# A change to a kernel

A Trainium2 kernel in Tile for eight cores. Each change is traced through the code before it is run; then its result is given, and at the end why.

## The inputs

From the reference program:

~~~python
D_MODEL = 1024
BATCH = 1
SEQ = 256
DEPTH = 2
D_RNN = D_MODEL
N_LRU_BLOCKS = 8
LRU_BLOCK = D_RNN // N_LRU_BLOCKS
CONV_WIDTH = 4
CONV_PAD_LEFT = 1
LRU_C = 8.0
HEAD_DIM = 64
HEADS_PER_GROUP = 4
WINDOWS = (128, 512, 2048)
DILATIONS = (1, 4, 16)
N_GROUPS = len(WINDOWS)
N_ATT_HEADS = N_GROUPS * HEADS_PER_GROUP
ATT_WIDTH = N_ATT_HEADS * HEAD_DIM
ATT_OUT = HEADS_PER_GROUP * HEAD_DIM
ROT_DIM = HEAD_DIM // 4
ROPE_THETA = 500000.0
BAND_BLOCK = 64
N_BRANCHES = 2
IN_WIDTH = 2 * D_RNN + 3 * ATT_WIDTH + N_BRANCHES * D_MODEL
D_FF = 2816
N_EXPERTS = 8
TOP_K = 2
D_EXPERT = 3584
N_DENSE = (DEPTH + 1) // 2
N_MOE = DEPTH // 2
RMS_EPS = 1e-6
kernel_name = "hybrid_rglru_dilated_attn_moe_encoder"
_drawn_inputs = setup_float32
def setup_float32(seed: int = 0) -> dict:
    key = jax.random.key(0)
    ks = jax.random.split(key, 24)
    f32 = jnp.float32
    def nrm(k, shape, fan_in):
        return jax.random.normal(k, shape, f32) * (fan_in ** -0.5)
    u = jax.random.uniform(ks[10], (DEPTH, 2, D_RNN), f32, 0.9, 0.999)
    a0 = u ** (1.0 / LRU_C)
    lru_lambda = jnp.log(a0) - jnp.log1p(-a0)
    return {
        "x": jax.random.normal(ks[0], (BATCH, SEQ, D_MODEL), f32),
        "norm_mix_g": 1.0 + 0.02 * jax.random.normal(ks[1], (DEPTH, D_MODEL), f32),
        "w_in": nrm(ks[2], (DEPTH, D_MODEL, IN_WIDTH), D_MODEL),
        "conv_w": nrm(ks[3], (DEPTH, CONV_WIDTH, D_RNN), CONV_WIDTH),
        "conv_b": 0.02 * jax.random.normal(ks[4], (DEPTH, D_RNN), f32),
        "w_rgate": nrm(ks[5], (DEPTH, 2, N_LRU_BLOCKS, LRU_BLOCK, LRU_BLOCK), LRU_BLOCK),
        "b_rgate": 0.02 * jax.random.normal(ks[6], (DEPTH, 2, D_RNN), f32),
        "w_igate": nrm(ks[7], (DEPTH, 2, N_LRU_BLOCKS, LRU_BLOCK, LRU_BLOCK), LRU_BLOCK),
        "b_igate": 0.02 * jax.random.normal(ks[8], (DEPTH, 2, D_RNN), f32),
        "lru_lambda": lru_lambda,
        "w_proj_lru": nrm(ks[11], (DEPTH, D_RNN, D_MODEL), D_RNN),
        "w_proj_att": nrm(ks[12], (DEPTH, ATT_OUT, D_MODEL), ATT_OUT),
        "w_out": nrm(ks[13], (DEPTH, D_MODEL, D_MODEL), D_MODEL),
        "norm_ffn_g": 1.0 + 0.02 * jax.random.normal(ks[14], (DEPTH, D_MODEL), f32),
        "w_dense_gate": nrm(ks[15], (N_DENSE, D_MODEL, D_FF), D_MODEL),
        "w_dense_up": nrm(ks[16], (N_DENSE, D_MODEL, D_FF), D_MODEL),
        "w_dense_down": nrm(ks[17], (N_DENSE, D_FF, D_MODEL), D_FF),
        "w_router": nrm(ks[18], (N_MOE, D_MODEL, N_EXPERTS), D_MODEL),
        "w_exp_gate": nrm(ks[19], (N_MOE, N_EXPERTS, D_MODEL, D_EXPERT), D_MODEL),
        "w_exp_up": nrm(ks[20], (N_MOE, N_EXPERTS, D_MODEL, D_EXPERT), D_MODEL),
        "w_exp_down": nrm(ks[21], (N_MOE, N_EXPERTS, D_EXPERT, D_MODEL), D_EXPERT),
        "final_norm_g": 1.0 + 0.02 * jax.random.normal(ks[22], (D_MODEL,), f32),
    }
def setup_float32(seed=0):
    import zlib
    import numpy as np
    out = dict(_drawn_inputs(seed))
    spreads = {}
    factors = {'b_rgate': 3.326, 'b_igate': 2.945, 'final_norm_g': 2.824}
    for name, (base, spread) in spreads.items():
        noise = np.random.default_rng([zlib.crc32(name.encode()), seed]).standard_normal(out[name].shape)
        drawn = base * np.exp(spread * noise) if base else spread * noise
        out[name] = __import__('jax').numpy.asarray(drawn.astype(out[name].dtype))
    for name, factor in factors.items():
        out[name] = (out[name] * factor).astype(out[name].dtype)
    return out
def setup_inputs():
    return {k: jnp.asarray(v).astype(jnp.bfloat16) for k, v in setup_float32(0).items()}
~~~

## The kernel

This version passes the check below. Parts that the changes do not touch are left out, as marked.

~~~python
import numpy as np
from concourse import mybir
import concourse.bass as bass
BF = mybir.dt.bfloat16
F32 = mybir.dt.float32
I32 = mybir.dt.int32
U32 = mybir.dt.uint32
ACTF = mybir.ActivationFunctionType
ALU = mybir.AluOpType
AX = mybir.AxisListType
G8 = [list(range(8))]
ALL = ("core_a", "core_b", "hbm")
EPS = 1e-6
WINDOW = 4.0
def input_shard_spec():
    return {
        "conv_w": (None, None, ALL),
        "conv_b": (None, ALL),
        "w_rgate": (None, None, ALL, None, None),
        "b_rgate": (None, None, ALL),
        "w_igate": (None, None, ALL, None, None),
        "b_igate": (None, None, ALL),
# ... lines 23 to 35 left out
    }
def _tables():
    pos = np.arange(256, dtype=np.float32)
    inv = (np.float32(500000.0) ** (-np.arange(0, 16, 2, dtype=np.float32) / np.float32(16))).astype(np.float32)
# ... lines 40 to 64 left out
class Arena:
    def __init__(self, pool, start, size):
        self.pool, self.at, self.end = pool, start, start + size
    def tile(self, shape, dt, name):
        n = int(np.prod(shape[1:])) * (2 if dt == BF else 4)
        n = (n + 31) // 32 * 32
        t = self.pool.tile(list(shape), dt, name=name, offset=self.at)
        self.at += n
        assert self.at <= self.end, (name, self.at, self.end)
        return t
def kernel(tc, ins, outs):
# ... lines 76 to 82 left out
    with (
# ... lines 84 to 87 left out
        tc.psum_pool(name="pst", bufs=1) as PST,
        tc.psum_pool(name="psx", bufs=1) as PX,
    ):
        KB = 1024
        mm = nc.tensor.matmul
        order = tc.manual_schedule(
            engines={mybir.EngineType.PE, mybir.EngineType.Activation, mybir.EngineType.DVE}
        )
        spid = nc.sync.partition_id()
        tpid = nc.tensor.partition_id()
        loads = []
        def load(dst, src):
            i = nc.sync.dma_start(out=dst, in_=src)
            seg = 2 * int(dst.shape[-1])
            cost = 2 * int(np.prod(dst.shape)) / 330e3 * max(1.0, 512 / seg)
            flight = cost
            for j in range(len(loads) - 1, -1, -1):
                flight += loads[j][1]
                if flight > WINDOW:
                    tc.add_manual_dep(
# ... lines 108 to 115 left out
        ident = C.tile([128, 128], BF, name="ident")
        identf = C.tile([128, 128], F32, name="identf")
        tab = C.tile([128, 384], BF, name="tab")
        tri, iota = tab[:, 0:128], tab[:, 128:384]
        ones = C.tile([128, 128], BF, name="ones")
        core = C.tile([128, 98], F32, name="core")
        NROW = 24
        prow = C.tile([NROW, 128], BF, name="prow")
        par = C.tile([128, NROW], F32, name="par")
        pay = C.tile([128, 146], F32, name="pay")
        xnG = C.tile([128, 8, 146], F32, name="xnG")
        R0 = Arena(M, 56 * KB, 56 * KB)
        RD = Arena(M, 112 * KB, 56 * KB)
        RX = Arena(M, 168 * KB, 27 * KB)
        def wset(a, l):
            return dict(
                xy=a.tile([128, 8, 2, 128], BF, f"wxy{l}"),
                gg=a.tile([128, 8, 2, 128], BF, f"wgg{l}"),
                q=a.tile([128, 8, 256], BF, f"wq{l}"),
                q0=a.tile([128, 8, 64], BF, f"wq0{l}"),
                gate=a.tile([128, 4, 128], BF, f"wgate{l}"),
                pl=a.tile([128, 8, 128], BF, f"wpl{l}"),
                pa=a.tile([64, 4, 128], BF, f"wpa{l}"),
                o=a.tile([128, 8, 128], BF, f"wo{l}"),
            )
        W0 = wset(R0, 0)
        fg = R0.tile([128, 8, 352], BF, "fg")
        fu = R0.tile([128, 8, 352], BF, "fu")
        fd = R0.tile([128, 3, 1024], BF, "fd")
        def rset(a1, a2, l):
            return dict(
                rx=a1.tile([128, 2, 8, 64], BF, f"rx{l}"),
                att=a1.tile([64, 8, 128], BF, f"attG{l}"),
                xg=a1.tile([128, 8, 130], F32, f"xgG{l}"),
                lru=a2.tile([128, 8, 256], BF, f"lruG{l}"),
                m=a2.tile([128, 8, 256], BF, f"mG{l}"),
            )
        GR0 = rset(R0, R0, 0)
        xT = [R0.tile([128, 256], F32, "xT0")] + [C.tile([128, 256], F32, name=f"xT{i}") for i in range(1, 4)]
        W1 = wset(RX, 1)
        GR1 = rset(RD, RX, 1)
        frx = RD.tile([128, 8, 256], BF, "frx")
        mask = RD.tile([128, 512], BF, "mask")
        mask0, maskd = mask[:, 0:256], mask[:, 256:512].rearrange("p (g f) -> p g f", g=2)
        convd = RD.tile([128, 8, 128], BF, "convd")
        actbase = RD.at
        x = ins["x"][0]
        xn = [M.tile([128, 1024], BF, name=f"xn{t}", offset=t * 2 * KB) for t in range(2)]
        xs = [M.tile([128, 1024], BF, name=f"xs{t}", offset=(5 + 2 * t) * KB) for t in range(2)]
        prow0 = C.tile([8, 128], BF, name="prow0")
        nc.sync.dma_start(out=ident[:], in_=d_id[:, :])
        for t in range(2):
            load(xn[t][:], x[t * 128 : (t + 1) * 128, :])
        nc.sync.dma_start(out=core[:], in_=d_core[bass.ds(spid, 1), :, :].rearrange("o p f -> (o p) f"))
        nc.scalar.dma_start(out=prow0[:], in_=ins["norm_mix_g"][0].rearrange("(k p) -> k p", p=128))
        wr = C.tile([128, 8], BF, name="wr")
        wrf = C.tile([128, 8], F32, name="wrf")
        gfr = C.tile([1, 256], BF, name="gfr")
        def small_loads():
            sd = nc.sync.dma_start
            sd(out=gfr[:, 128:256], in_=ins["norm_mix_g"][1:2, bass.ds(spid * 128, 128)])
            sd(out=wr[:], in_=ins["w_router"][0])
        def load_w(W, l):
            w = ins["w_in"][l].rearrange("(k p) f -> p k f", p=128)
            H = (slice(0, 4), slice(4, 8))
# ... lines 181 to 219 left out
        ed = ins["w_exp_down"][0, 0].rearrange("(k p) f -> p k f", p=128)
        def load_gu(src, dst):
            for qt in range(8):
                for k in range(8):
                    c = slice(qt * 448, qt * 448 + 448)
                    load(dst[:, k, c], src[:, k, c])
        with order:
            mhalf = C.tile([128, 2], F32, name="mhalf")
            nc.vector.memset(mhalf[:], -0.5)
            warm = C.tile([128, 1], F32, name="warm")
            epst = C.tile([128, 1], F32, name="epst")
            nc.vector.memset(epst[:], 1024 * EPS)
            two = C.tile([128, 1], F32, name="two")
            nc.vector.memset(two[:], 2.0)
            nc.scalar.preload_act_table_set("natural_log_exp_and_others")
            def rsqrt(o, i):
                nc.vector.tensor_scalar(o, i, 1024 * EPS, None, ALU.add)
                nc.gpsimd.tensor_tensor(o, o, mhalf[:, 0 : o.shape[-1]], ALU.pow)
            nc.vector.memset(ones[:], 1.0)
            def keep_warm(n):
                ps = PA.tile([128, 512], F32, name="pa")
                for _ in range(n):
                    mm(ps[:], lhsT=ones[:], rhs=ones[:].unsqueeze(1).to_broadcast([128, 4, 128]), start=True, stop=True)
            keep_warm(4)
            A = Arena(M, actbase, 168 * KB - actbase)
            hT = A.tile([128, 8, 256], BF, "hT")
            act_after_hn = A.at
            rr = C.tile([128, 8], F32, name="rr")
            pp0 = PST.tile([128, 1024], BF, name="tp")
            nc.tensor.transpose(pp0[:, 0:8], prow0[:], ident[0:8, 0:8])
            gm0 = C.tile([128, 8], F32, name="gm0")
            nc.vector.tensor_scalar(gm0[:], pp0[:, 0:8], 32.0, None, ALU.mult)
# ... lines 252 to 254 left out
            for t in range(2):
                pt = PA.tile([128, 512], F32, name="pa")[:].bitcast(BF)
                for k in range(8):
                    nc.tensor.transpose(pt[:, k * 128 : (k + 1) * 128], xn[t][:, k * 128 : (k + 1) * 128], ident[:])
                nc.vector.tensor_tensor(
                    hT[:, 0:6, t * 128 : (t + 1) * 128],
# ... lines 261 to 268 left out
            rsqrt(rr[:, 2:4], rr[:, 0:2])
            def conv_diag(l):
                for j in range(4 * l, 4 * l + 4):
                    nc.gpsimd.tensor_scalar(convd[:, j, :], ident[:], par[:, j : j + 1], None, ALU.mult)
            g32 = C.tile([128, 3], F32, name="g32")
            hb = C.tile([128, 8], F32, name="hb")
            sp = C.tile([128, 3, 4], F32, name="sp")
            sp4 = C.tile([128, 4], F32, name="sp4")
            gfin = C.tile([128, 128], F32, name="gfin")
            def params_a():
                pp = PST.tile([128, 1024], BF, name="tp")
                nc.tensor.transpose(pp[:, 0:NROW], prow[:], ident[0:NROW, 0:NROW])
                nc.vector.tensor_copy(par[:], pp[:, 0:NROW])
                conv_diag(0)
            def params_b():
                nc.vector.tensor_scalar(hb[:], par[:, 10:18], 0.5, None, ALU.mult)
                lam = par[:, 18:22]
                nc.scalar.activation(out=sp[:, 0, :], in_=lam, func=ACTF.Abs)
                nc.scalar.activation(out=sp[:, 1, :], in_=sp[:, 0, :], func=ACTF.Exp, scale=-1.0)
                nc.scalar.activation(out=sp[:, 1, :], in_=sp[:, 1, :], func=ACTF.Ln, bias=1.0)
                nc.scalar.preload_act_table_set("exp_and_others")
                nc.vector.tensor_scalar(sp[:, 2, :], lam, -1.0, 0.0, ALU.mult, ALU.max)
                nc.vector.tensor_tensor(sp[:, 0, :], sp[:, 1, :], sp[:, 2, :], ALU.add)
                nc.vector.tensor_scalar(sp4[:], sp[:, 0, :], 4.0, None, ALU.mult)
            def late_params():
                nc.vector.tensor_scalar(g32[:, 0:2], par[:, 22:24], 32.0, None, ALU.mult)
                nc.vector.tensor_copy(wrf[:], wr[:])
                nc.vector.tensor_copy(identf[:], ident[:])
                pgf = PX.tile([128, 512], F32, name="px")
                mm(pgf[:, 0:128], lhsT=ones[0:1, :], rhs=gfr[:, 0:128], start=True, stop=True)
                mm(pgf[:, 128:129], lhsT=gfr[:, 128:256], rhs=ones[0:1, 0:1], start=True, stop=True)
                nc.vector.tensor_scalar(g32[:, 2:3], pgf[:, 128:129], 32.0, None, ALU.mult)
                nc.vector.tensor_scalar(gfin[:], pgf[:, 0:128], 32.0, None, ALU.mult)
                conv_diag(1)
                po = PST.tile([128, 1024], BF, name="tp")
                for t in range(2):
                    nc.tensor.transpose(po[:, t * 128 : (t + 1) * 128], xn[t][:, bass.ds(tpid * 128, 128)], ident[:])
                nc.scalar.copy(xT[0][:], po[:, 0:256])
            wg = M.tile([128, 8, 3584], BF, name="wg", offset=0)
            load_gu(eg, wg)
            def rows_to_cols_a(rst, A):
                dg = A.tile([128, 2, 2, 128], BF, "dg")
                for t in range(2):
                    nc.vector.tensor_scalar(dg[:, 0, t, :], ident[:], rst[:, t : t + 1], None, ALU.mult)
                for t in range(2):
                    nc.vector.scalar_tensor_tensor(dg[:, 1, t, :], ident[:], rst[:, t : t + 1], dg[:, 0, t, :], ALU.mult, ALU.subtract)
                return dg
            def rows_to_cols_b(dg):
                pr2 = PX.tile([128, 512], F32, name="px")
                for i in range(2):
                    mm(pr2[:, 0:256], lhsT=ones[:], rhs=dg[:, i, :, :].rearrange("p t f -> p (t f)"), start=i == 0, stop=i == 1)
                return pr2
            def rows_to_cols(rst, A):
                pr2 = rows_to_cols_b(rows_to_cols_a(rst, A))
                rb = A.tile([128, 256], F32, "rb")
                nc.scalar.copy(rb[:], pr2[:, 0:256])
                return rb
            def finish_stats(R, A):
                rs = A.tile([128, 4], F32, "rs")
                nc.vector.tensor_reduce(rs[:, 0:2], R["xg"][:, :, 128:130].rearrange("p r s -> p s r"), axis=AX.X, op=ALU.add)
                rsqrt(rs[:, 2:4], rs[:, 0:2])
                return rs[:, 2:4]
            def mixer(l, W, R, cc, sems, hT, xin, xout, gnext):
                A = Arena(M, act_after_hn, 168 * KB - act_after_hn)
                rst = rr[:, 2:4] if l == 0 else finish_stats(R, A)
                rx = R["rx"]
                snd = A.tile([128, 4, 2, 2, 64], BF, "snd")
                pqs = []
                for t in range(2):
                    pq = PA.tile([128, 512], F32, name="pa")
# ... lines 339 to 345 left out
                rb = A.tile([128, 256], F32, "rb")
# ... lines 347 to 351 left out
                for t in range(2):
# ... lines 353 to 355 left out
                    m1 = A.tile([128, 4, 16], F32, f"m1{t}")
                    m2 = A.tile([128, 4, 2, 8], F32, f"m2{t}")
# ... lines 358 to 370 left out
                px = PA.tile([128, 512], F32, name="pa")
                for k in range(8):
                    mm(px[:, 0:256], lhsT=W["xy"][:, k, 0, :], rhs=hT[:, k, :], start=k == 0, stop=k == 7)
                py = PA.tile([128, 512], F32, name="pa")
                def y_part(ks):
                    for k in ks:
                        mm(py[:, 0:256], lhsT=W["xy"][:, k, 1, :], rhs=hT[:, k, :], start=k == 0, stop=k == 7)
                if l == 1:
                    y_part(range(8))
                p0 = PA.tile([128, 512], F32, name="pa")
                for k in range(8):
                    mm(p0[:, 0:64], lhsT=hT[:, k, bass.ds((tpid % 2) * 128, 128)], rhs=W["q0"][:, k, :], start=k == 0, stop=k == 7)
                ro = A.tile([128, 2], F32, "ro")
# ... lines 384 to 386 left out
                xp = A.tile([128, 264], BF, "xp")
                nc.gpsimd.memset(xp[:, 0:1], 0.0)
                nc.gpsimd.memset(xp[:, 257:264], 0.0)
                nc.vector.tensor_tensor(xp[:, 1:257], px[:, 0:256], rb[:], ALU.mult)
                ge3 = A.tile([128, 256], F32, "ge3")
                if l == 0:
# ... lines 393 to 395 left out
                q0 = A.tile([128, 64], BF, "q0")
                q0s = A.tile([128, 64], F32, "q0s")
                nc.scalar.activation(out=q0s[:], in_=p0[:, 0:64], func=ACTF.Copy, scale=ro[:, 1:2])
                r1 = A.tile([128, 16], F32, "r1")
                r2 = A.tile([128, 2, 8], F32, "r2")
# ... lines 401 to 405 left out
                pc = PA.tile([128, 512], F32, name="pa")
# ... lines 407 to 410 left out
                xc = A.tile([128, 256], BF, "xc")
                xcf = A.tile([128, 256], F32, "xcf")
                nc.scalar.activation(out=xc[:], in_=pc[:, 0:256], func=ACTF.Identity, bias=par[:, 8 + l : 9 + l])
                nc.vector.tensor_scalar(xcf[:], pc[:, 0:256], par[:, 8 + l : 9 + l], None, ALU.add)
                pg = PSS.tile([128, 1024], F32, name="ps")
                for j in range(4):
                    mm(pg[:, j * 256 : (j + 1) * 256], lhsT=W["gate"][:, j, :], rhs=xc[:], start=True, stop=True)
                if l == 0:
                    y_part(range(4, 8))
                tg_at = A.at
                tg = A.tile([128, 4, 256], F32, "tgate")
# ... lines 422 to 426 left out
                ge = A.tile([128, 3, 256], F32, "ge")
# ... lines 428 to 430 left out
                la = A.tile([128, 2, 256], F32, "la")
# ... lines 432 to 436 left out
                av = A.tile([128, 2, 256], F32, "av")
                th = A.tile([128, 2, 256], F32, "th")
                e2 = A.tile([128, 2, 256], F32, "e2")
# ... lines 440 to 444 left out
                pt = PST.tile([128, 1024], BF, name="tp")
                qk = A.tile([128, 6, 128], BF, "qk")
                nc.tensor.transpose(pt[:, 0:128], rx[:, 0, 0:2, :].rearrange("p a d -> p (a d)"), ident[:])
                for t in range(2):
                    nc.tensor.transpose(pt[:, (2 + t) * 128 : (3 + t) * 128], rx[:, t, 3:5, :].rearrange("p a d -> p (a d)"), ident[:])
                    nc.tensor.transpose(pt[0:64, (4 + t) * 128 : (5 + t) * 128], rx[:, t, 2, :], ident[:])
                nc.tensor.transpose(pt[0:64, 128:256], q0[:], ident[:])
                ix = A.tile([128, 2, 256], F32, "ix")
                nc.vector.scalar_tensor_tensor(
# ... lines 454 to 459 left out
                S = PSS.tile([128, 1024], F32, name="ps")
                Sv = S[:, 0:768].rearrange("p (g f) -> p g f", g=3)
                mm(S[:, 0:256], lhsT=ident[:], rhs=mask0, start=True, stop=False, skip_group_check=True)
                mm(S[:, 256:512], lhsT=ident[:], rhs=maskd[:, 0:1, :].to_broadcast([128, 2, 128]), start=False, stop=False, skip_group_check=True)
                mm(S[:, 512:768], lhsT=ident[:], rhs=maskd[:, 1:2, :].to_broadcast([128, 2, 128]), start=True, stop=False)
                mm(Sv[:, 1, :], lhsT=qk[0:64, 0, :], rhs=qk[0:64, 2:4, :].rearrange("p a b -> p (a b)"), start=False, stop=False, skip_group_check=True)
                mm(Sv[:, 2, :], lhsT=qk[64:128, 0, :], rhs=qk[64:128, 2:4, :].rearrange("p a b -> p (a b)"), start=False, stop=True)
                mm(Sv[:, 0, :], lhsT=qk[0:64, 1, :], rhs=qk[0:64, 4:6, :].rearrange("p a b -> p (a b)"), start=False, stop=True, skip_group_check=True)
                tp1 = e2
                nc.vector.scalar_tensor_tensor(tp1[:], e2[:], 1.0, th[:], ALU.add, ALU.mult)
                sm = A.tile([128, 4], F32, "sm")
                nc.vector.tensor_reduce(sm[:, 0:1], S[:, 0:768], axis=AX.X, op=ALU.max, negate=True)
                nc.vector.scalar_tensor_tensor(ge[:, 2, :], ge[:, 1, :], 1.0, ge3[:], ALU.add, ALU.mult)
                P = A.tile([128, 3, 256], BF, "P")
                def root(d):
                    nc.scalar.activation(out=tp1[:, d, :], in_=tp1[:, d, :], func=ACTF.Ln, scale=0.25)
                    nc.scalar.activation(out=tp1[:, d, :], in_=tp1[:, d, :], func=ACTF.Exp, scale=0.5)
                root(0)
                nc.scalar.activation(out=P[:], in_=Sv, func=ACTF.Exp, bias=sm[:, 0:1], accum_out=sm[:, 1:2])
                root(1)
                pgg = PA.tile([128, 512], F32, name="pa")
                for j in range(2):
                    for k in range(8):
                        mm(pgg[:, j * 256 : (j + 1) * 256], lhsT=W["gg"][:, k, j, :], rhs=hT[:, k, :], start=k == 0, stop=k == 7)
                hh = A.tile([128, 2, 256], F32, "hh")
                nc.vector.tensor_tensor(ix[:, 0, :], ix[:, 0, :], tp1[:, 0, :], ALU.mult)
                nc.vector.tensor_tensor_scan(hh[:, 0, :], av[:, 0, :], ix[:, 0, :], 0.0, ALU.mult, ALU.add)
                nc.vector.reciprocal(sm[:, 2:3], sm[:, 1:2])
                dgs = A.tile([128, 128], BF, "dgs")
                nc.vector.tensor_scalar(dgs[:], ident[:], sm[:, 2:3], None, ALU.mult)
                nc.vector.tensor_tensor(ix[:, 1, :], ix[:, 1, :], tp1[:, 1, :], ALU.mult)
                keep_warm(4)
                pt2 = PSS.tile([128, 1024], F32, name="ps")
                for i in range(6):
                    mm(pt2[:, i * 128 : (i + 1) * 128], lhsT=P[:, i // 2, (i % 2) * 128 : (i % 2 + 1) * 128], rhs=dgs[:], start=True, stop=True)
                PT = A.tile([128, 6, 128], BF, "PT")
                nc.scalar.copy(PT[:, 0:4, :].rearrange("p a b -> p (a b)"), pt2[:, 0:512])
                nc.scalar.copy(PT[:, 4:6, :].rearrange("p a b -> p (a b)"), pt2[:, 512:768])
                nc.vector.tensor_tensor_scan(hh[:, 1, ::-1], av[:, 1, ::-1], ix[:, 1, ::-1], 0.0, ALU.mult, ALU.add)
                pat = PA.tile([128, 512], F32, name="pa")
                for i in range(6):
                    mm(pat[0:64, 0:128], lhsT=rx[:, i % 2, 5 + i // 2, :], rhs=PT[:, i, :], start=i == 0, stop=i == 5)
                attb = A.tile([64, 128], BF, "attb")
                nc.scalar.copy(attb[:], pat[0:64, 0:128])
                nc.scalar.preload_act_table_set("exp_and_others")
                nc.vector.tensor_tensor(hh[:, 0, :], hh[:, 0, :], hh[:, 1, :], ALU.add)
                lru = A.tile([128, 256], BF, "lru")
                nc.vector.scalar_tensor_tensor(lru[:], hh[:, 0, :], 0.5, ge[:, 2, :], ALU.mult, ALU.mult)
# ... lines 508 to 511 left out
                if l == 0:
                    late_params()
                keep_warm(10)
                B = Arena(M, tg_at, 8 * KB)
                tb = B.tile([128, 2, 256], F32, "tb")
# ... lines 517 to 520 left out
                xg0 = B.tile([128, 256], F32, "xg0")
                nc.gpsimd.tensor_scalar(xg0[:], xin[:], g32[:, gnext : gnext + 1], None, ALU.mult)
                gh = B.tile([128, 1], F32, "gh")
                nc.gpsimd.tensor_scalar(gh[:], g32[:, gnext : gnext + 1], 0.5, None, ALU.mult)
                pb = PA.tile([128, 512], F32, name="pa")
                for h in range(4):
                    mm(pb[:, 256:512], lhsT=W["pa"][:, h, :], rhs=R["att"][:, 2 * h : 2 * h + 2, :].rearrange("p a b -> p (a b)"), start=h == 0, stop=h == 3)
                pb2 = PA.tile([128, 512], F32, name="pa")
                for k in range(8):
                    mm(pb2[:, 0:256], lhsT=W["pl"][:, k, :], rhs=R["lru"][:, k, :], start=k == 0, stop=k == 7)
                mg = B.tile([128, 2, 256], F32, "mg")
                nc.vector.scalar_tensor_tensor(mg[:, 1, :], tb[:, 1, :], 1.0, pb[:, 256:512], ALU.add, ALU.mult)
                nc.vector.scalar_tensor_tensor(mg[:, 0, :], tb[:, 0, :], 1.0, pb2[:, 0:256], ALU.add, ALU.mult)
                mb = B.tile([128, 256], BF, "mb")
                nc.vector.tensor_tensor(mb[:], mg[:, 0, :], mg[:, 1, :], ALU.add)
                cc.remote_dma_broadcast_einops(R["m"][:], mb[:], remote_sem=sems[3], repeat="R p f -> S p R f")
                cc.wait_inc(sems[3], 16, acquire=[R["m"][:]])
                keep_warm(10)
                pw = PA.tile([128, 512], F32, name="pa")
                for k in range(8):
                    mm(pw[:, 0:256], lhsT=W["o"][:, k, :], rhs=R["m"][:, k, :], start=k == 0, stop=k == 7)
                if l == 0:
                    xg = B.tile([128, 130], F32, "xg")
                    nc.vector.scalar_tensor_tensor(xout[:], pw[:, 0:256], 0.5, xin[:], ALU.mult, ALU.add)
                    nc.vector.scalar_tensor_tensor(xg[:, 0:128].bitcast(BF), pw[:, 0:256], gh[:, 0:1], xg0[:], ALU.mult, ALU.add)
                else:
                    xg = B.tile([128, 256], F32, "xg")
# ... lines 548 to 550 left out
            def gather(xg, xsl, R, cc, sa):
                A = Arena(M, act_after_hn, 168 * KB - act_after_hn)
                sq = A.tile([128, 256], BF, "sq")
                nc.scalar.activation(out=sq[:], in_=xsl[:], func=ACTF.Square)
                pr = PA.tile([128, 512], F32, name="pa")
                for t in range(2):
                    mm(pr[:, t : t + 1], lhsT=sq[:, t * 128 : (t + 1) * 128], rhs=ones[:, 0:1], start=True, stop=True)
                nc.scalar.copy(xg[:, 128:130], pr[:, 0:2])
                cc.remote_dma_broadcast_einops(R["xg"][:], xg[:], remote_sem=sa, repeat="R p f -> S p R f")
                keep_warm(7)
                cc.wait_inc(sa, 16, acquire=[R["xg"][:]])
            shared = [GR0[k][:] for k in GR0] + [GR1[k][:] for k in GR1] + [frx[:], xnG[:]]
            with tc.collective(replica_groups=G8, shared_outs=shared, sems=12) as cc:
# ... lines 564 to 566 left out
                A = Arena(M, act_after_hn + 4 * KB, 164 * KB - act_after_hn)
                hN = GR0["xg"][:].bitcast(BF)[:, :, 0:256]
                fh = A.tile([128, 3, 256], BF, "fh")
                pfs = []
                rb = None
                for m in range(3):
                    n = 128 if m < 2 else 96
                    pf = PA.tile([128, 512], F32, name="pa")
# ... lines 575 to 579 left out
                    zz = A.tile([128, 256], F32, f"fz{m}")
                    tt = A.tile([128, 256], F32, f"ft{m}")
# ... lines 582 to 585 left out
                xg0 = A.tile([128, 256], F32, "fxg0")
                nc.gpsimd.tensor_scalar(xg0[:], xT[1][:], g32[:, 2:3], None, ALU.mult)
                gh = A.tile([128, 1], F32, "fgh")
                nc.gpsimd.tensor_scalar(gh[:], g32[:, 2:3], 0.5, None, ALU.mult)
                fs = A.tile([128, 8, 256], BF, "fsnd")
                pdv = [PX.tile([128, 512], F32, name="px")[:]] + [PA.tile([128, 512], F32, name="pa")[:] for _ in range(3)]
                for ms in ((0, 1), (2,)):
                    for j in range(4):
                        pd = pdv[j]
                        for jj in range(2):
                            for m in ms:
                                n = 128 if m < 2 else 96
                                mm(
# ... lines 599 to 602 left out
                                    stop=m == 2,
                                    skip_group_check=True,
                                )
                        if ms[0]:
# ... lines 607 to 612 left out
                cc.wait_inc(sm[5], 16, acquire=[frx[:]])
                keep_warm(10)
                pd = PA.tile([128, 512], F32, name="pa")
                for k in range(8):
                    mm(pd[:, 0:256], lhsT=ident[:], rhs=frx[:, k, :], start=k == 0, stop=k == 7)
                fy = A.tile([128, 256], F32, "fy")
                nc.vector.tensor_tensor(fy[:], pd[:, 0:256], rb[:], ALU.mult)
                xg = A.tile([128, 130], F32, "fxg")
                nc.vector.scalar_tensor_tensor(xT[2][:], fy[:], 0.5, xT[1][:], ALU.mult, ALU.add)
                nc.vector.scalar_tensor_tensor(xg[:, 0:128].bitcast(BF), fy[:], gh[:, 0:1], xg0[:], ALU.mult, ALU.add)
                wu = M.tile([128, 8, 3584], BF, name="wu", offset=56 * KB)
# ... lines 624 to 626 left out
                A = Arena(M, act_after_hn, 168 * KB - act_after_hn)
                xb = A.tile([128, 256], BF, "xb3")
                nc.scalar.copy(xb[:], xg[:])
                sq = A.tile([128, 256], BF, "sq2")
                nc.scalar.activation(out=sq[:], in_=xT[3][:], func=ACTF.Square)
                pt = PST.tile([128, 1024], BF, name="tp")
                pl = PA.tile([128, 512], F32, name="pa")
                for t in range(2):
                    ts = slice(t * 128, (t + 1) * 128)
                    mm(pl[:, t * 9 : t * 9 + 8], lhsT=xg[:, ts], rhs=wrf[:], start=True, stop=True)
                for t in range(2):
                    ts = slice(t * 128, (t + 1) * 128)
                    nc.tensor.transpose(pt[:, ts], xb[:, ts], ident[:])
                for t in range(2):
                    ts = slice(t * 128, (t + 1) * 128)
                    mm(pl[:, t * 9 + 8 : t * 9 + 9], lhsT=sq[:, ts], rhs=ones[:, 0:1], start=True, stop=True)
                nc.scalar.copy(pay[:, 0:128].bitcast(BF), pt[:, 0:256])
                nc.vector.tensor_copy(pay[:, 128:146], pl[:, 0:18])
                cc.remote_dma_broadcast_einops(xnG[:], pay[:], remote_sem=sm[11], repeat="R p f -> S p R f")
                cc.wait_inc(sm[11], 16, acquire=[xnG[:]])
            wd = M.tile([128, 28, 1024], BF, name="wd", offset=112 * KB)
# ... lines 648 to 653 left out
            L = Arena(M, 168 * KB, 27 * KB)
            heT = L.tile([128, 28, 256], BF, "heT")
            XeT = L.tile([128, 8, 256], BF, "XeT")
            x3n = L.tile([128, 2, 128], F32, "x3n")
            Sc = L.tile([128, 2, 256], BF, "Sc")
            tE = [L.tile([128, 256], F32, f"tE{i}") for i in range(2)]
            yT = L.tile([128, 8, 256], BF, "yT")
# ... lines 661 to 664 left out
            oh = L2.tile([128, 2, 256], BF, "oh")
            ohw = L.tile([128, 2, 256], BF, "ohw")
            pes = [PA.tile([128, 2, 256], F32, name="pa") for i in range(4)]
            for i in range(4):
                mm(pes[i][:].rearrange("p a b -> p (a b)"), lhsT=ident[:], rhs=yT[:, 0:2, :].rearrange("p a b -> p (a b)"), start=True, stop=True)
            for i in range(3):
                for _ in range(1):
                    mm(pes[i][:].rearrange("p a b -> p (a b)"), lhsT=ident[:], rhs=yT[:, 0:2, :].rearrange("p a b -> p (a b)"), start=True, stop=True)
            rt = C.tile([128, 64], F32, name="rt")
            ssum = C.tile([128, 2, 9], F32, name="ssum")
            v8 = C.tile([128, 2, 8], F32, name="v8")
            i8 = C.tile([128, 2, 8], U32, name="i8")
            nc.vector.tensor_reduce(
                ssum[:].rearrange("p a b -> p (a b)"), xnG[:, :, 128:146].rearrange("p r s -> p s r"), axis=AX.X, op=ALU.add
            )
            rstd = rt[:, 0:2]
            rsqrt(rstd, ssum[:, :, 8])
            xv = xnG[:].bitcast(BF)
            for t in range(2):
                nc.vector.max(v8[:, t, :], ssum[:, t, 0:8])
                nc.vector.max_index(i8[:, t, :], v8[:, t, :], ssum[:, t, 0:8])
            eq = rt[:, 4:8]
            eqv = eq.rearrange("p (t i) -> p t i", t=2)
            nc.vector.tensor_scalar(eqv, i8[:, :, 0:2], core[:, 96:97], None, ALU.is_equal)
            sel = C.tile([128, 2], BF, name="sel")
            nc.vector.tensor_tensor(sel[:], eqv[:, :, 0], eqv[:, :, 1], ALU.add)
            nc.vector.tensor_scalar(rt[:, 8:10], sel[:], -512.0, 512.0, ALU.mult, ALU.add)
            nc.vector.tensor_tensor(rt[:, 12:14], v8[:, :, 1], v8[:, :, 0], ALU.subtract)
            nc.vector.tensor_tensor(rt[:, 12:14], rt[:, 12:14], rstd, ALU.mult)
            nc.scalar.activation(out=rt[:, 14:16], in_=rt[:, 12:14], func=ACTF.Exp)
            nc.scalar.preload_act_table_set("silu_and_others")
            ppc = PSS.tile([128, 1024], F32, name="ps")
            ppos = ppc[:, 0:512]
            pcnt = ppc[:, 512:1024]
            mm(ppos[:, 0:2], lhsT=tri, rhs=sel[:], start=True, stop=False, skip_group_check=True)
            mm(ppos[:, 1:2], lhsT=ones[:], rhs=sel[:, 0:1], start=False, stop=True, skip_group_check=True)
            mm(pcnt[0:1, 0:1], lhsT=ones[:, 0:1], rhs=sel[:, 0:1], start=True, stop=False)
            mm(pcnt[0:1, 0:1], lhsT=ones[:, 0:1], rhs=sel[:, 1:2], start=False, stop=True)
            cnt = C.tile([1, 1], I32, name="cnt")
            nc.vector.tensor_scalar(cnt[:], pcnt[0:1, 0:1], 1.0, None, ALU.max)
            nc.vector.tensor_tensor(rt[:, 10:12], rt[:, 8:10], ppos[:, 0:2], ALU.add)
            for t in range(2):
                nc.vector.tensor_scalar(oh[:, t, :], iota, rt[:, 10 + t : 11 + t], rt[:, t : t + 1], ALU.is_equal, ALU.mult)
            sh = {}
            for nm, eng in (("pe", nc.tensor), ("act", nc.scalar), ("dve", nc.vector)):
                n = eng.value_load(cnt[0:1, 0:1], min_val=1, max_val=256)
                r1 = eng.shape_register(0)
                eng.move_shape([r1], [[(1, n)]])
                sh[nm] = r1
                if nm == "act" or nm == "dve":
                    r2 = eng.shape_register(1)
                    eng.move_shape([r2], [[(1, n), (256, 2)]])
                    sh[nm + "2"] = r2
            def dyn(ap, r):
                return ap.shape_from_register(sh[r])
            for j in range(4):
                px = pes[j]
                for jj in range(2):
                    for t in range(2):
                        mm(dyn(px[:, jj, :], "pe"), lhsT=xv[:, 2 * j + jj, t * 128 : (t + 1) * 128], rhs=dyn(oh[:, t, :], "pe"), start=t == 0, stop=t == 1)
                if j % 2:
                    nc.scalar.activation(out=dyn(XeT[:, 2 * j : 2 * j + 2, :], "act2"), in_=dyn(px[:], "act2"), func=ACTF.Copy)
                else:
                    nc.vector.tensor_copy(dyn(XeT[:, 2 * j : 2 * j + 2, :], "dve2"), dyn(px[:], "dve2"))
            nc.vector.tensor_scalar(rt[:, 16:18], rt[:, 14:16], 1.0, None, ALU.add)
            nc.vector.reciprocal(rt[:, 18:20], rt[:, 16:18])
            nc.vector.tensor_tensor(rt[:, 20:22], rt[:, 14:16], eqv[:, :, 1], ALU.mult)
            nc.vector.tensor_tensor(rt[:, 20:22], rt[:, 20:22], eqv[:, :, 0], ALU.add)
            nc.vector.tensor_tensor(rt[:, 22:24], rt[:, 20:22], rt[:, 18:20], ALU.mult)
            for t in range(2):
                nc.vector.tensor_scalar(ohw[:, t, :], iota, rt[:, 10 + t : 11 + t], rt[:, 22 + t : 23 + t], ALU.is_equal, ALU.mult)
            for m in range(28):
                pe = pes[m % 4]
                for j, w in enumerate((wg, wu)):
                    for k in range(8):
                        mm(dyn(pe[:, j, :], "pe"), lhsT=w[:, k, m * 128 : (m + 1) * 128], rhs=dyn(XeT[:, k, :], "pe"), start=k == 0, stop=k == 7)
                te = tE[m % 2]
                nc.scalar.activation(out=dyn(te[:], "act"), in_=dyn(pe[:, 0, :], "act"), func=ACTF.Silu)
                nc.vector.tensor_tensor(heT[:, m, :], te[:], pe[:, 1, :], ALU.mult)
            pt = PST.tile([128, 1024], BF, name="tp")
            for hf in range(2):
                for t in range(2):
                    nc.tensor.transpose(
                        pt[:, (hf * 2 + t) * 128 : (hf * 2 + t + 1) * 128], ohw[:, t, hf * 128 : (hf + 1) * 128], ident[:]
                    )
            nc.scalar.copy(Sc[:].rearrange("p a b -> p (a b)"), pt[:, 0:512])
            pn = PSS.tile([128, 1024], F32, name="ps")
            for t in range(2):
                nc.tensor.transpose(pn[:, t * 128 : (t + 1) * 128], xT[3][:, t * 128 : (t + 1) * 128], identf[:])
            nc.vector.tensor_copy(x3n[:].rearrange("p a b -> p (a b)"), pn[:, 0:256])
            nc.scalar.preload_act_table_set("sqrt_and_others")
            TL = Arena(M, 0, 56 * KB)
            yn = TL.tile([128, 2, 1024], BF, "yn")
            osnd = [TL.tile([128, 8, 128], BF, f"osnd{t}") for t in range(2)]
            orx = [TL.tile([128, 8, 128], BF, f"orx{t}") for t in range(2)]
            fpay = [TL.tile([128, 66], F32, f"fpay{t}") for t in range(2)]
            fG = [TL.tile([128, 8, 66], F32, f"fG{t}") for t in range(2)]
            fin = [TL.tile([128, 1024], BF, f"fin{t}") for t in range(2)]
            x4 = [TL.tile([128, 128], F32, f"x4{t}") for t in range(2)]
            scr = [TL.tile([128, 128], F32, f"scr{t}") for t in range(2)]
            fs2 = [TL.tile([128, 4], F32, f"fs2{t}") for t in range(2)]
            with tc.collective(replica_groups=G8, shared_outs=[o[:] for o in orx + fG], sems=4) as cc:
                sm = cc.sems
                def down(c, k0, k1):
                    for k in range(k0, k1):
                        mm(
                            dyn(pes[c // 2][:, c % 2, :], "pe"),
                            lhsT=wd[:, k, c * 128 : (c + 1) * 128],
                            rhs=dyn(heT[:, k, :], "pe"),
                            start=k == 0 and c % 2 == 0,
                            stop=k == 27,
                            skip_group_check=True,
                        )
                def scatter(j):
                    po = PA.tile([128, 512], F32, name="pa")
                    pts = [po[:, 0:256], po[:, 256:512] if j < 3 else PX.tile([128, 512], F32, name="px")[:, 0:256]]
                    for t in range(2):
                        for hf in range(2):
                            mm(pts[t], lhsT=Sc[:, hf, t * 128 : (t + 1) * 128], rhs=yn[:, hf, j * 256 : (j + 1) * 256], start=hf == 0, stop=hf == 1)
                    for t in range(2):
                        dst = osnd[t][:, 2 * j : 2 * j + 2, :].rearrange("p a b -> p (a b)")
                        if t == 0:
                            nc.scalar.copy(dst, pts[t])
                        else:
                            nc.vector.tensor_copy(dst, pts[t])
                def unturn(j):
                    if j % 2:
                        pt = PSS.tile([128, 1024], F32, name="ps")[:].bitcast(BF)[:, 0:512]
                    else:
                        pt = PST.tile([128, 1024], BF, name="tp")[:, 0:512]
                    for hf in range(2):
                        for jj in range(2):
                            nc.tensor.transpose(
                                pt[:, hf * 256 + jj * 128 : hf * 256 + (jj + 1) * 128], yT[:, 2 * j + jj, hf * 128 : (hf + 1) * 128], ident[:]
                            )
                    nc.vector.tensor_copy(yn[:, :, j * 256 : (j + 1) * 256], pt.rearrange("p (h f) -> p h f", h=2))
                for k0, k1 in ((0, 10), (10, 18), (18, 22)):
                    for c in range(8):
                        down(c, k0, k1)
                for j in range(4):
                    if j > 1:
                        scatter(j - 2)
                    for k0, k1 in ((22, 25), (25, 28)):
                        for c in (2 * j, 2 * j + 1):
                            down(c, k0, k1)
                    nc.scalar.activation(out=dyn(yT[:, 2 * j : 2 * j + 2, :], "act2"), in_=dyn(pes[j][:], "act2"), func=ACTF.Copy)
                    if j:
                        unturn(j - 1)
                unturn(3)
                scatter(2)
                scatter(3)
                for t in range(2):
                    cc.remote_dma_broadcast_einops(orx[t][:], osnd[t][:], remote_sem=sm[t], rearrange="R p S c -> S p R c")
                for t in range(2):
                    cc.wait_inc(sm[t], 16, acquire=[orx[t][:]])
                    pf = PA.tile([128, 512], F32, name="pa")
                    for k in range(8):
                        mm(pf[:, 0:128], lhsT=ident[:], rhs=orx[t][:, k, :], start=k == 0, stop=k == 7)
                    nc.vector.tensor_tensor(x4[t][:], pf[:, 0:128], x3n[:, t, :], ALU.add)
                    nc.vector.tensor_tensor(fpay[t][:, 0:64].bitcast(BF), x4[t][:], gfin[:], ALU.mult)
                    nc.scalar.activation(out=scr[t][:], in_=x4[t][:], func=ACTF.Square, accum_out=fpay[t][:, 64:65])
                    nc.vector.memset(fpay[t][:, 65:66], 0.0)
                    cc.remote_dma_broadcast_einops(fG[t][:], fpay[t][:], remote_sem=sm[2 + t], repeat="R p f -> S p R f")
                for t in range(2):
                    cc.wait_inc(sm[2 + t], 16, acquire=[fG[t][:]])
                    nc.vector.tensor_reduce(fs2[t][:, 0:1], fG[t][:, :, 64], axis=AX.X, op=ALU.add)
                    nc.scalar.activation(out=fs2[t][:, 2:3], in_=fs2[t][:, 0:1], func=ACTF.Sqrt, bias=epst[:, 0:1])
                    nc.vector.reciprocal(fs2[t][:, 1:2], fs2[t][:, 2:3])
                for t in range(2):
                    nc.vector.tensor_scalar(
                        fin[t][:].rearrange("p (r c) -> p r c", r=8), fG[t][:].bitcast(BF)[:, :, 0:128], fs2[t][:, 1:2], None, ALU.mult
                    )
                    nc.sync.dma_start(out=out[0, t * 128 : (t + 1) * 128, :], in_=fin[t][:])
~~~

## The check

Each version is built for the chip and then run in the instruction-level simulator with its race detector on. The run must end, and the outputs must be finite and agree with the reference within bounds. A version can fail by a data race, a semaphore race, a deadlock, NaN or inf, wrong values, a read of memory that it has not written, or a refusal by the build. The simulator fills memory that was never written with NaN and refuses most reads of bytes that still belong to an earlier tile. Tile gives a tile its slot at its first write; tiles of one tag take their slots in the order in which the code first writes them, while other ready work may be reordered; a deadlock over slots is found when the kernel is built.

## Change 1, to the kernel above

~~~diff
--- before.py
+++ after.py
@@ -488,7 +488,6 @@
                 dgs = A.tile([128, 128], BF, "dgs")
                 nc.vector.tensor_scalar(dgs[:], ident[:], sm[:, 2:3], None, ALU.mult)
                 nc.vector.tensor_tensor(ix[:, 1, :], ix[:, 1, :], tp1[:, 1, :], ALU.mult)
-                keep_warm(4)
                 pt2 = PSS.tile([128, 1024], F32, name="ps")
                 for i in range(6):
                     mm(pt2[:, i * 128 : (i + 1) * 128], lhsT=P[:, i // 2, (i % 2) * 128 : (i % 2 + 1) * 128], rhs=dgs[:], start=True, stop=True)
@@ -700,8 +699,8 @@
             mm(ppos[:, 1:2], lhsT=ones[:], rhs=sel[:, 0:1], start=False, stop=True, skip_group_check=True)
             mm(pcnt[0:1, 0:1], lhsT=ones[:, 0:1], rhs=sel[:, 0:1], start=True, stop=False)
             mm(pcnt[0:1, 0:1], lhsT=ones[:, 0:1], rhs=sel[:, 1:2], start=False, stop=True)
-            cnt = C.tile([1, 1], I32, name="cnt")
-            nc.vector.tensor_scalar(cnt[:], pcnt[0:1, 0:1], 1.0, None, ALU.max)
+            cnt = C.tile([1, 2], I32, name="cnt")
+            nc.vector.tensor_scalar(cnt[:, 0:1], pcnt[0:1, 0:1], 1.0, None, ALU.max)
             nc.vector.tensor_tensor(rt[:, 10:12], rt[:, 8:10], ppos[:, 0:2], ALU.add)
             for t in range(2):
                 nc.vector.tensor_scalar(oh[:, t, :], iota, rt[:, 10 + t : 11 + t], rt[:, t : t + 1], ALU.is_equal, ALU.mult)
@@ -726,6 +725,8 @@
                     nc.scalar.activation(out=dyn(XeT[:, 2 * j : 2 * j + 2, :], "act2"), in_=dyn(px[:], "act2"), func=ACTF.Copy)
                 else:
                     nc.vector.tensor_copy(dyn(XeT[:, 2 * j : 2 * j + 2, :], "dve2"), dyn(px[:], "dve2"))
+            nc.vector.tensor_scalar(rt[0:1, 24:25], pcnt[0:1, 0:1], -12.0, 912.0, ALU.mult, ALU.add)
+            nc.vector.tensor_scalar(cnt[:, 1:2], rt[0:1, 24:25], 1.0, 512.0, ALU.max, ALU.min)
             nc.vector.tensor_scalar(rt[:, 16:18], rt[:, 14:16], 1.0, None, ALU.add)
             nc.vector.reciprocal(rt[:, 18:20], rt[:, 16:18])
             nc.vector.tensor_tensor(rt[:, 20:22], rt[:, 14:16], eqv[:, :, 1], ALU.mult)
@@ -787,6 +788,19 @@
                             nc.scalar.copy(dst, pts[t])
                         else:
                             nc.vector.tensor_copy(dst, pts[t])
+                nf = nc.tensor.value_load(cnt[0:1, 1:2], min_val=1, max_val=512)
+                rf = nc.tensor.shape_register(1)
+                nc.tensor.move_shape([rf], [[(1, nf)]])
+                wps = PX.tile([128, 512], F32, name="px")
+                def filler(n):
+                    for _ in range(n):
+                        mm(
+                            wps[:].shape_from_register(rf),
+                            lhsT=ident[:],
+                            rhs=heT[:, 0:2, :].rearrange("p a b -> p (a b)").shape_from_register(rf),
+                            start=True,
+                            stop=True,
+                        )
                 def unturn(j):
                     if j % 2:
                         pt = PSS.tile([128, 1024], F32, name="ps")[:].bitcast(BF)[:, 0:512]
@@ -798,21 +812,25 @@
                                 pt[:, hf * 256 + jj * 128 : hf * 256 + (jj + 1) * 128], yT[:, 2 * j + jj, hf * 128 : (hf + 1) * 128], ident[:]
                             )
                     nc.vector.tensor_copy(yn[:, :, j * 256 : (j + 1) * 256], pt.rearrange("p (h f) -> p h f", h=2))
-                for k0, k1 in ((0, 10), (10, 18), (18, 22)):
+                for k0, k1 in ((0, 6), (6, 10), (10, 13), (13, 16), (16, 18), (18, 20), (20, 22)):
                     for c in range(8):
                         down(c, k0, k1)
+                    filler(3)
                 for j in range(4):
-                    if j > 1:
-                        scatter(j - 2)
                     for k0, k1 in ((22, 25), (25, 28)):
                         for c in (2 * j, 2 * j + 1):
                             down(c, k0, k1)
                     nc.scalar.activation(out=dyn(yT[:, 2 * j : 2 * j + 2, :], "act2"), in_=dyn(pes[j][:], "act2"), func=ACTF.Copy)
+                    if j < 3:
+                        filler(1)
                     if j:
                         unturn(j - 1)
+                    if j > 1:
+                        scatter(j - 2)
                 unturn(3)
                 scatter(2)
                 scatter(3)
+                keep_warm(4)
                 for t in range(2):
                     cc.remote_dma_broadcast_einops(orx[t][:], osnd[t][:], remote_sem=sm[t], rearrange="R p S c -> S p R c")
                 for t in range(2):
@@ -830,7 +848,6 @@
                     nc.vector.tensor_reduce(fs2[t][:, 0:1], fG[t][:, :, 64], axis=AX.X, op=ALU.add)
                     nc.scalar.activation(out=fs2[t][:, 2:3], in_=fs2[t][:, 0:1], func=ACTF.Sqrt, bias=epst[:, 0:1])
                     nc.vector.reciprocal(fs2[t][:, 1:2], fs2[t][:, 2:3])
-                for t in range(2):
                     nc.vector.tensor_scalar(
                         fin[t][:].rearrange("p (r c) -> p r c", r=8), fG[t][:].bitcast(BF)[:, :, 0:128], fs2[t][:, 1:2], None, ALU.mult
                     )
~~~

### Trace

1. The hunks in order.
   - Mixer: `keep_warm(4)` before `pt2` is removed (one `pa` tile fewer per layer).
   - `cnt` grows from `[1, 1]` to `[1, 2]` I32, and its first write goes to `cnt[:, 0:1]`.
   - Two DVE ops after the `XeT` loop read `pcnt` (tag `ps`), write `rt[0:1, 24:25]`, then `cnt[:, 1:2]`.
   - Second collective: a PE `value_load`, PE shape register 1, a `px` tile `wps`, and `filler`, which multiplies `ident` by `heT[:, 0:2, :]`.
   - `down` is cut into seven k ranges with `filler(3)` after each; `filler(1)` is added for j < 3; `scatter(j - 2)` moves after `unturn(j - 1)`; `keep_warm(4)` is added after `scatter(3)`.
   - The last `for t in range(2):` is removed, so `fin` and the output DMA join the preceding loop.

2. The removed `keep_warm(4)`. It wrote a `pa` tile that nothing read, and it contains no wait and no increment. Can the shifted use of `pa` slots hurt? After `pgg` the tiles are now `pat`, the `keep_warm(10)` tile, `pb`, `pb2`. The reader of `pgg` is not printed. With one allocation fewer between `pgg` and every later tile, could a tile now land on `pgg` while it is needed? A slot is handed over only when its last accessor is done. The last printed consumers of this stage are `mg[:, 1, :]` and `mg[:, 0, :]`, reading `tb`, `pb` and `pb2`, not `pgg`. The number of live tiles only falls, so the removal adds no new wait.

3. `cnt`. Word 0 is written by `nc.vector.tensor_scalar(cnt[:, 0:1], pcnt[0:1, 0:1], 1.0, None, ALU.max)` and read by three `value_load(cnt[0:1, 0:1], ...)`. Word 1 is written later by DVE. If dependencies were kept for the whole tile, that write would wait for the PE and ACT loads, which stand earlier in code order and wait only on word 0. There is no cycle either way. The growth is 4 bytes.

4. `pcnt` lifetime. It is `ppc[:, 512:1024]`, the second bank of a `ps` tile. Is that slot reused before the new read? The next `ps` tile in code order is `pn`, first written by the `xT[3]` transposes after the 28-trip expert loop; the new read comes before that loop. Its release now waits for the new DVE op, which depends on nothing later. The PE writes between the count and the read go to `pes`, in other banks. The accumulation into `pcnt[0:1, 0:1]` ended with `stop=True`, so the count is whole.

5. Values. With count n the first op gives 912 - 12n: 912 for n = 0, 144 for n = 64, -2160 for n = 256. The second gives `max 1`, `min 512`: 512, 144, 1. All are integers exact in fp32, so the conversion to I32 is exact, and they meet `min_val=1, max_val=512`. Is column 24 of `rt` shared? The other columns used run to `rt[:, 22:24]`; the tile has 64. The DVE op takes one PSUM input, which the Trainium skill permits, and writes fp32 and I32 to SBUF.

6. DVE neighbours: the second op reads `rt[0:1, 24:25]` just written by the first. The skill warns that VectorE's drain does not make a same-engine read after write safe. Both are tracked tile accesses, and Tile supplies the semaphores; neither is inside a critical section.

7. The PE registers. Earlier PE code uses `shape_register(0)` only; `shape_register(1)` was taken for ACT and DVE, each on its own engine. So `dyn(..., "pe")` keeps count n in register 0 while `rf` uses register 1. Matmuls already queued with register 0 see no change. The load waits for DVE's word 1, written before the expert loop.

8. Filler extents. `wps[:]` is `[128, 512]` F32, one 2 KiB bank, and the rhs is 2 × 256 = 512 contiguous BF elements. A register value of at most 512 stays inside both. The moving operand limit of 512 is met. Both operands take the same register, so shapes agree.

9. Does the filler read columns that were not written? `heT` is written by `nc.vector.tensor_tensor(heT[:, m, :], te[:], pe[:, 1, :], ALU.mult)` over all 256 columns, not through `dyn`; m = 0 and m = 1 cover all 512. Are those values finite beyond n? `pe` was filled at full width from `yT` by the `pes` matmuls. `te` beyond n is filled on lines 661 to 664 or not at all, and those are left out. But that same full-width multiply already reads `te[:]` in the version that passes, where NaN on the way would be a failure. The filler therefore adds no unwritten byte. Its result goes only to `wps`, which no instruction reads.

10. `px` slot. PX has `bufs=1`. First writes in order: earlier `px` tiles, then `wps` at the first `filler(3)`, then `px` in `scatter(3)`. Fillers run 7 × 3 = 21 times in the split loop and 3 times for j = 0, 1, 2, all before `scatter(3)`. Is `wps` still held when `scatter(3)` wants the slot? Its last accessor is the filler at j = 2, earlier on the same PE order. No cycle.

11. `has_written`. Filler uses `start=True` in the `px` bank; `pes` lie in `pa` banks. The skill limits the clear to the bank written, so open `down` groups are not disturbed. The ranges (0,6),(6,10),(10,13),(13,16),(16,18),(18,20),(20,22) cover 0 to 21 once; then (22,25),(25,28) finish. For c = 0, k = 0 `start` clears the bank; c = 1, k = 0 overwrites clear bits; k = 6 onward adds. The sum is unchanged.

12. Moved `scatter`. At j = 2: ACT evacuates `pes[2]`, filler, `unturn(1)`, then `scatter(0)`, which reads `yn[:, hf, 0:256]`, written by `unturn(0)` at j = 1, and needs a `pa` slot. `pes[0]` had its last access at j = 0. At j = 3: `unturn(2)`, `scatter(1)`, with `yn` slice 1 written at j = 2. Then `unturn(3)`, `scatter(2)`, `scatter(3)`. `yn` slices 2 and 3 precede their readers, and `pes[2]`, `pes[3]` are already evacuated. Could the manual order lock? Each copy on ACT and DVE follows its PE producers in code order, and every slot release precedes its next taker, so all edges point forward.

13. Added `keep_warm(4)`. It takes one `pa` slot, free at the latest once the `scatter(0)` copies finish; those copies are earlier in ACT and DVE order. The `pf` tiles follow and have the same freedom. The sends of `osnd` do not depend on it.

14. The merged final loop. For t = 0: wait on `sm[2]`, reduce, `Sqrt`, reciprocal, `fin[0]`, output DMA; then t = 1 on `sm[3]`. Does the wait for t = 1 now depend on something behind it? Both `fG` sends come from the previous loop, on every core, before this one. `fin[0]` uses only `fG[0]` and `fs2[0]`, both ready. Each semaphore is still met once with 16.

15. Weighing: the register-shaped fillers are the riskiest new access. The full-width `heT[:, m, :]` multiply closes their reads, the clamp to 512 their extent, and the fillers preceding `scatter(3)` their slot. What remains is how the builder treats a second PE shape register, which nothing printed speaks against. The forecast is a pass.

Verdict before the run: it passes the check (chance of passing: 86 in 100).

### Result

The version passed the check.

## Why change 1 passed

A near version read memory that it had not written, or went out of bounds:

~~~text
concourse.bass_interp.WorkerFailure: Worker process crashed during simulation: 1 (exit code 1), 2 (exit code 1), 4 (exit code 1), 5 (exit code 1), 6 (exit code 1), 7 (exit code 1)
Worker 1 raised RuntimeError: Attempt to read data for sbuf tensor XeT_1249 (id: 168) accessed memory that's potentially conflicting with
- wpl1_152 (line 71, id: 40)
(The other workers' errors are in this exception's `raised`, and on stderr.)
~~~

From that version to this one:

~~~diff
--- before.py
+++ after.py
@@ -798,5 +798,5 @@
                             wps[:].shape_from_register(rf),
                             lhsT=ident[:],
-                            rhs=XeT[:, 0:2, :].rearrange("p a b -> p (a b)").shape_from_register(rf),
+                            rhs=heT[:, 0:2, :].rearrange("p a b -> p (a b)").shape_from_register(rf),
                             start=True,
                             stop=True,
~~~

The riskiest place is the filler's moving operand. Its width comes from `rf`, clamped to 1 to 512, so on a core with a small count it can span both 256-column rows of whatever tile it reads. That tile must therefore be written at full width.

`heT` is: `nc.vector.tensor_tensor(heT[:, m, :], te[:], pe[:, 1, :], ALU.mult)` writes all 256 columns for every m, and m = 0 and 1 cover the 512.

The near version read `XeT[:, 0:2, :]` instead. `XeT` is filled only through `dyn(XeT[:, 2 * j : 2 * j + 2, :], "dve2")` or `"act2"`, which is n columns of each row. Columns n to 255 keep the bytes of the earlier tenant of that region. The message names it: reading `XeT` touched bytes that may still be `wpl1`, a weight tile of `W1`, which is laid in `RX`, the same 27 KB at 168 KB that `L` reuses. Swapping one operand name is the whole difference between the two versions.

The output side is safe because `wps` is written under the same register and read by nothing. Its one `px` slot is free again before `scatter(3)`, since the last filler is issued at j = 2.

On a chip. No chip run of this version is shown, and a pass in the simulator leaves that open.

The trace in hindsight. The forecast was right. Steps 8 and 9 decided it: the clamp to 512, and the full-width write of `heT`, which the near version's failure confirms as the point that matters. Step 9 leaned on left-out lines for the columns of `te` beyond n, arguing from the unchanged multiply that already reads `te[:]`; the pass agrees with that. The pass also settles step 15's doubt about a second PE shape register, for the build and the simulator. Step 13's slot reasoning for the added `keep_warm(4)` and step 14's merged loop likewise held in this run.

To carry over. When a dummy matmul with a register-set width is added to fill time, check that its operand tile was written over the largest width the register can hold, not only over the columns that a dynamic-width write filled.
